# A change to a kernel

A Trainium2 kernel in Tile. Each change is traced through the code before it is run; then its result is given, and at the end why.

## The inputs

From the reference program:

~~~python
D_MODEL = 1024
BATCH = 1
SEQ = 1024
DEPTH = 2
GRID_W = 64
CTX_LEN = 256
HEAD_DIM = 64
ATTN_HEADS = (D_MODEL // 2) // HEAD_DIM
ATTN_KV_HEADS = 2
ATTN_WIDTH = ATTN_HEADS * HEAD_DIM
KV_WIDTH = ATTN_KV_HEADS * HEAD_DIM
Q_BLOCK = 128
ROPE_THETA = 10000.0
HG_DIM = 64
HG_HEADS = (D_MODEL // 4) // HG_DIM
HG_WIDTH = HG_HEADS * HG_DIM
HG_CHUNK = 64
F_MIN = 1e-30
FT_DIM = 64
FT_GROUPS = (D_MODEL // 4) // FT_DIM
FT_WIDTH = FT_GROUPS * FT_DIM
MIX_WIDTH = ATTN_WIDTH + HG_WIDTH + FT_WIDTH
PROJ_WIDTH = ATTN_WIDTH + 2 * KV_WIDTH + 5 * HG_WIDTH + FT_WIDTH
D_FF = 2816
CONV_W = 3
ALPHA = (2 * DEPTH) ** 0.25
BETA = (8 * DEPTH) ** -0.25
EPS = 1e-6
kernel_name = 'hymba_style_hgrn2_fnet_gqa_prefix_dit'
_drawn_inputs = setup_inputs
def setup_inputs(seed: int = 0) -> dict:
    key = jax.random.key(seed)
    ks = jax.random.split(key, 21)
    f32 = jnp.float32
    def nrm(k, shape, s):
        return jax.random.normal(k, shape, f32) * s
    return {
        'x': nrm(ks[0], (BATCH, SEQ, D_MODEL), 1.0),
        'c': nrm(ks[1], (BATCH, D_MODEL), 1.0),
        'ctx': nrm(ks[2], (BATCH, CTX_LEN, D_MODEL), 1.0),
        'c_ctx': nrm(ks[3], (D_MODEL,), 1.0),
        'w_ada': nrm(ks[4], (DEPTH, D_MODEL, 6 * D_MODEL), 0.5 * D_MODEL ** -0.5),
        'b_ada': nrm(ks[5], (DEPTH, 6 * D_MODEL), 0.02),
        'w_in': nrm(ks[6], (DEPTH, D_MODEL, PROJ_WIDTH), D_MODEL ** -0.5),
        'q_norm': 1.0 + nrm(ks[7], (DEPTH, HEAD_DIM), 0.02),
        'k_norm': 1.0 + nrm(ks[8], (DEPTH, HEAD_DIM), 0.02),
        'hg_lb': nrm(ks[9], (DEPTH, 2, HG_WIDTH), 0.5),
        'hg_norm': 1.0 + nrm(ks[10], (DEPTH, HG_DIM), 0.02),
        'ft_w': nrm(ks[11], (DEPTH, FT_GROUPS, FT_DIM, FT_DIM), FT_DIM ** -0.5),
        'w_out': nrm(ks[12], (DEPTH, MIX_WIDTH, D_MODEL), BETA * MIX_WIDTH ** -0.5),
        'ln1_g': 1.0 + nrm(ks[13], (DEPTH, D_MODEL), 0.02),
        'ln1_b': nrm(ks[14], (DEPTH, D_MODEL), 0.02),
        'w_up': nrm(ks[15], (DEPTH, D_MODEL, 2 * D_FF), D_MODEL ** -0.5),
        'conv_w': nrm(ks[16], (DEPTH, CONV_W, 2 * D_FF), CONV_W ** -0.5),
        'conv_b': nrm(ks[17], (DEPTH, 2 * D_FF), 0.02),
        'w_down': nrm(ks[18], (DEPTH, D_FF, D_MODEL), BETA * D_FF ** -0.5),
        'ln2_g': 1.0 + nrm(ks[19], (DEPTH, D_MODEL), 0.02),
        'ln2_b': nrm(ks[20], (DEPTH, D_MODEL), 0.02),
    }
def setup_inputs(seed=0):
    import zlib
    import numpy as np
    out = dict(_drawn_inputs(seed))
    spreads = {}
    factors = {'ctx': 8.0,
     'c_ctx': 8.0,
     'b_ada': 5.413,
     'q_norm': 8.0,
     'k_norm': 8.0,
     'hg_lb': 8.0,
     'hg_norm': 30.217,
     'conv_b': 8.0}
    for name, (base, spread) in spreads.items():
        noise = np.random.default_rng([zlib.crc32(name.encode()), seed]).standard_normal(out[name].shape)
        drawn = base * np.exp(spread * noise) if base else spread * noise
        out[name] = __import__('jax').numpy.asarray(drawn.astype(out[name].dtype))
    for name, factor in factors.items():
        out[name] = (out[name] * factor).astype(out[name].dtype)
    return out
~~~

## The kernel

This version passes the check below. Parts that the changes do not touch are left out, as marked.

~~~python
from contextlib import ExitStack, nullcontext
from itertools import chain, product
import numpy as np
import concourse.bass as bass
import concourse.tile as tile
from concourse import mybir
from concourse.masks import make_identity
from concourse._compat import with_exitstack
F32 = mybir.dt.float32
F32R = mybir.dt.float32r
I32 = mybir.dt.int32
AF = mybir.ActivationFunctionType
ALU = mybir.AluOpType
AX = mybir.AxisListType
PSUM = bass.MemoryType.PSUM
P = 128
D = 1024
KD = D // P
SEQ = 1024
CTX = 256
T = CTX + SEQ
NT = T // P
NCT = CTX // P
DEPTH = 2
HD = 64
NH = 8
HG = 4
DFF = 2816
NJ = DFF // P
ALPHA = (2 * DEPTH) ** 0.25
EPS = 1e-6
F_MIN = 1e-30
GRID_W = 64
ROPE_THETA = 10000.0
# ... lines 35 to 41 stand in the diff
P_BUFS = {512: 10, 256: 5}
AHEAD = {"qk": 50, "max": 50, "exp": 0, "pt": 0, "split": 0, "pv": 0}
SIDE = {"p1": (0, 0), "ft": (0, 0), "hg": (0, 0)}
C_Q, C_KV, C_HQ, C_HI, C_FF, C_FB, C_HG, C_FT = 0, 512, 768, 1024, 1280, 1536, 1792, 2048
def shape_constants():
    f32 = np.float32
    nf = HD // 4
    inv = np.power(f32(ROPE_THETA), -np.arange(nf, dtype=f32) / f32(nf)).astype(f32)
    tok = np.arange(SEQ)
    cos, sin = [], []
    for pos in (tok // GRID_W, tok % GRID_W):
        ang = (pos.astype(f32)[:, None] * inv).astype(f32)
        co, si = np.cos(ang).astype(f32), np.sin(ang).astype(f32)
        cos += [co, co]
        sin += [-si, si]
    out = {"k_cos": np.concatenate(cos, 1), "k_sin": np.concatenate(sin, 1)}
    for nm, n in (("x", SEQ), ("c", CTX)):
        h = n // 2
        nrm = 1.0 / np.sqrt(n * HD)
        a = 2 * np.pi * ((np.arange(h)[:, None] * np.arange(h)[None, :]) % n) / n
        out[f"k_ct_{nm}"] = (np.cos(a) * nrm).astype(f32)
        out[f"k_st_{nm}"] = (np.sin(a) * nrm).astype(f32)
        out[f"k_alt_{nm}"] = (np.where(np.arange(h) % 2 == 0, nrm, -nrm)).astype(f32)[None, :]
    a = 2 * np.pi * ((np.arange(HD)[:, None] * np.arange(HD)[None, :]) % HD) / HD
    z = np.zeros((HD, HD))
    out["k_cd"] = np.block([[np.cos(a), z], [z, np.cos(a)]]).astype(f32)
    out["k_sd"] = np.block([[np.sin(a), z], [z, np.sin(a)]]).astype(f32)
    s, t = np.arange(P)[:, None], np.arange(32)[None, :]
    out["k_mask"] = np.stack([(((s % 32) >> v) == ((t >> v) ^ 1)) for v in range(5)], 1).astype(np.int32)
    return out
@with_exitstack
def hybrid_backbone_kernel(ctx: ExitStack, tc: tile.TileContext, A: dict, out: bass.AP):
    nc = tc.nc
    def pool(name, bufs=1, **kw):
        return tc.tile_pool(name=name, bufs=bufs, reuse_waits="tile", **kw)
    const = ctx.enter_context(pool("const"))
    wp = ctx.enter_context(pool("wp"))
    sm = ctx.enter_context(pool("sm", 2))
    def ahead(what):
        return tc.high_priority(offset=AHEAD[what]) if AHEAD[what] else nullcontext()
    def f32(ap):
        return ap.bitcast(F32)
    def scratch(name, shape, dt=F32):
        return tc.dram_tile(shape, dt, name=name)
    ident = const.tile([P, P], F32, name="ident")
    make_identity(nc, ident)
    identr = const.tile([P, P], F32R, name="identr")
    nc.scalar.copy(identr, ident)
    zcol = const.tile([P, KD], F32, name="zcol")
    nc.vector.memset(zcol, 0.0)
    mhalf = const.tile([P, KD], F32, name="mhalf")
    nc.vector.memset(mhalf, -0.5)
    def rsqrt(o, x, eps):
        nc.gpsimd.tensor_scalar(out=o, in0=x, scalar1=eps, scalar2=None, op0=ALU.add)
        nc.gpsimd.tensor_tensor(out=o, in0=o, in1=mhalf[:, 0:o.shape[-1]], op=ALU.pow)
    def w_raw(src, shape, rp=None, nraw=2, tag="raw"):
        raw = (rp or wp).tile([P, 1024], F32, tag=tag, bufs=nraw, name="raw")
        v = raw.rearrange("p (a b) -> p a b", a=shape[0])
        nc.sync.dma_start(out=v, in_=src)
        return raw, v
    def w_split(src, shape, hp=None, tag="", bufs=3, eng=None, rp=None, nraw=2):
        raw, _ = w_raw(src, shape, rp, nraw)
        hp = hp or wp
        hi = hp.tile([P, 1024], F32R, tag="whi" + tag, bufs=bufs, name="whi")
        lo = hp.tile([P, 1024], F32R, tag="wlo" + tag, bufs=bufs, name="wlo")
        nc.scalar.copy(hi, raw)
        (eng or nc.gpsimd).tensor_tensor(out=lo, in0=raw, in1=f32(hi), op=ALU.subtract)
        return tuple(t.rearrange("p (a b) -> p a b", a=shape[0]) for t in (hi, lo))
    def w_stream(units):
        ahead = [w_split(*units[0])]
        for n in range(len(units)):
            if n + 1 < len(units):
                ahead.append(w_split(*units[n + 1]))
            yield ahead.pop(0)
    def mm3(o, a, b, start, stop):
# ... lines 117 to 153 left out
    def condition_columns(pp):
# ... lines 155 to 157 left out
        nc.scalar.activation(out=scol[:, :, 0], in_=cols["ccol"], func=AF.Silu)
        nc.scalar.activation(out=scol[:, :, 1], in_=cols["cccol"], func=AF.Silu)
    def parameter_columns(pp):
# ... lines 161 to 179 left out
        nc.scalar.activation(out=lbt, in_=lbt, func=AF.Exp)
        nc.vector.tensor_tensor(out=lb, in0=lbt[:, 0:4], in1=lbt[:, 4:8], op=ALU.add)
        nc.vector.reciprocal(out=lb, in_=lb)
        nc.vector.tensor_tensor(out=lb, in0=lb, in1=lbt[:, 4:8], op=ALU.mult)
        nc.vector.tensor_scalar(out=omlb, in0=lb, scalar1=-1.0, scalar2=1.0, op0=ALU.mult, op1=ALU.add)
# ... lines 185 to 187 left out
    def ada(l, i, u, rp, nraw, tag, bank):
        acc = psu([P, 256], "pada", bank)
        wsrc = A["w_ada"][l].rearrange("k (i g u n) -> i u k g n", i=3, g=4, u=2)
        for k in range(KD):
            _, raw = w_raw(wsrc[i, u, k * P:(k + 1) * P], (4, 256), rp, nraw, tag)
            for g in range(4):
                nc.tensor.matmul(acc[32 * g:32 * g + 32, :], lhsT=scol[:, k, :], rhs=raw[:, g, :],
# ... lines 195 to 203 left out
        nc.vector.tensor_tensor(out=row, in0=acc, in1=bias, op=ALU.add)
        dst = ada_d[l].rearrange("s (i g u n) -> i u s g n", i=3, g=4, u=2)
        for g in range(4):
            nc.sync.dma_start(out=dst[i, u, :, g, :], in_=row[32 * g:32 * g + 2, :])
# ... lines 208 to 219 left out
    def mod_cols(l, which, ln, s):
# ... lines 221 to 229 left out
        nc.vector.tensor_tensor(out=b, in0=bb, in1=a, op=ALU.mult)
        nc.vector.tensor_tensor(out=b, in0=b, in1=sh, op=ALU.add)
        nc.vector.tensor_tensor(out=a, in0=a, in1=g, op=ALU.mult)
# ... lines 233 to 239 left out
    def put_T(yt, dst, c0, pp, bufs=2, tag="u"):
        for half in range(2):
            t = transposed(yt, half, tag)
            st = pp.tile([P, 4, P], F32, tag="stT", bufs=bufs, name="stT")
            if half:
                nc.vector.tensor_copy(st, t.rearrange("p (q n) -> p q n", q=4))
            else:
                nc.scalar.copy(st, t.rearrange("p (q n) -> p q n", q=4))
            nc.sync.dma_start(
                out=dst[half * 512:(half + 1) * 512, c0:c0 + P].rearrange("(q p) n -> p q n", p=P), in_=st
            )
    def modulate(hi, lo, raw, src, cols, eng):
        a, b = cols
        nc.vector.tensor_scalar(out=raw, in0=src, scalar1=a, scalar2=b, op0=ALU.mult, op1=ALU.add)
        nc.scalar.copy(hi, raw)
# ... lines 255 to 264 left out
    BLK = [(0, CTX), (CTX, 512), (CTX + 512, 512)]
# ... lines 266 to 290 left out
    def project_xs(ww, hT, use, tiles, acc_tile, stages):
        wv = [next(ww), next(ww)]
        for i in tiles:
            b, o = blk_of(i)
            acc = acc_tile([P, 256], "pxs")
            for k in range(KD):
                w = wv[k // 4]
                mm3(acc, (hT[b][0][:, k, o:o + P], hT[b][1][:, k, o:o + P]),
                    (w[0][:, k % 4, :], w[1][:, k % 4, :]), k == 0, k == KD - 1)
            stages.push(use(i, acc))
            yield 2.7
    def project_ws(ww, hT, dst, blks, acc_tile, st, stages, block_first=False, keep=None):
        wv = {}
        for x, y in product(blks, range(2)) if block_first else product(range(2), blks):
            b, cc = (x, y) if block_first else (y, x)
            if cc not in wv:
                wv[cc] = next(ww)
            wh, wl = wv[cc]
            o, n = BLK[b]
            acc = acc_tile([P, 512], "pws")
            for k in range(KD):
                mm3(acc[:, 0:n], (wh[:, k, :], wl[:, k, :]), (hT[b][0][:, k, :], hT[b][1][:, k, :]),
# ... lines 313 to 315 left out
            t = st.tile([P, 512], F32, tag="ev", bufs=2, name="ev")
            if keep:
                keep(t[:, 0:n], acc[:, 0:n], cc)
            elif cc % 2:
                nc.vector.tensor_copy(t[:, 0:n], acc[:, 0:n])
            else:
                nc.scalar.copy(t[:, 0:n], acc[:, 0:n])
            nc.sync.dma_start(out=dst[cc, :, o:o + n], in_=t[:, 0:n])
            stages.push(None)
            yield 2.5e-3 * n
    def project_qkv(l, ww, hT, st, S, bg, tiles):
        xs_tiles = [i for i in tiles if l == 0 or i >= NCT]
        gq = st.tile([P, 2, HD], F32, name="gq")
        nc.sync.dma_start(out=gq[:, 0, :], in_=A["q_norm"][l, :].partition_broadcast(P))
        nc.sync.dma_start(out=gq[:, 1, :], in_=A["k_norm"][l, :].partition_broadcast(P))
        nc.vector.tensor_scalar(out=gq[:, 1, :], in0=gq[:, 1, :], scalar1=8.0, scalar2=None, op0=ALU.mult)
        def norm_rope(i, acc, nh, gi, tab):
            w = nh * HD
            av = acc.rearrange("p (h c) -> p h c", h=nh)
            sq = st.tile([P, 256], F32, tag="sq", bufs=1, name="sq")
            sv = sq[:, 0:w].rearrange("p (h c) -> p h c", h=nh)
            nc.scalar.activation(out=sv, in_=av, func=AF.Square)
            ss = st.tile([P, 4], F32, tag="ss", bufs=4, name="ss")
            nc.vector.tensor_reduce(out=ss[:, 0:nh], in_=sv, axis=AX.X, op=ALU.add)
            rsqrt(ss[:, 0:nh], ss[:, 0:nh], 64 * EPS)
            qa = st.tile([P, 256], F32, tag="qa", bufs=3, name="qa")
            qav = qa[:, 0:w].rearrange("p (h c) -> p h c", h=nh)
            if i < NCT:
                nc.vector.tensor_tensor(out=qav, in0=av, in1=gq[:, gi, None, :].to_broadcast([P, nh, HD]), op=ALU.mult)
            else:
                x = i - NCT
                qb = st.tile([P, 256], F32, tag="qb", bufs=2, name="qb")
                nc.vector.tensor_tensor(out=qav, in0=av, in1=tab[:, x, 0, None, :].to_broadcast([P, nh, HD]), op=ALU.mult)
                q5 = acc.rearrange("p (h a r f) -> p h a r f", h=nh, a=2, r=2)
                b5 = qb[:, 0:w].rearrange("p (h a r f) -> p h a r f", h=nh, a=2, r=2)
                s5 = tab[:, x, 1, :].rearrange("p (a r f) -> p a r f", a=2, r=2)
                for r in range(2):
                    nc.vector.tensor_tensor(
                        out=b5[:, :, :, r, :], in0=q5[:, :, :, 1 - r, :],
                        in1=s5[:, None, :, r, :].to_broadcast([P, nh, 2, 16]), op=ALU.mult)
                nc.vector.tensor_tensor(out=qa[:, 0:w], in0=qa[:, 0:w], in1=qb[:, 0:w], op=ALU.add)
            yield
            nc.vector.tensor_tensor(out=qav, in0=qav, in1=ss[:, 0:nh, None].to_broadcast([P, nh, HD]), op=ALU.mult)
            return qav
        def rope_table(gi, nm):
            tab = st.tile([P, SEQ // P, 2, HD], F32, tag="ropeg", bufs=2, name=nm)
            nc.sync.dma_start(out=tab[:, :, 0, :], in_=A["k_cos"].rearrange("(i p) c -> p i c", p=P))
            nc.sync.dma_start(out=tab[:, :, 1, :], in_=A["k_sin"].rearrange("(i p) c -> p i c", p=P))
            nc.gpsimd.tensor_tensor(
                out=tab[:, :, 0, :], in0=tab[:, :, 0, :],
                in1=gq[:, gi, None, :].to_broadcast([P, SEQ // P, HD]), op=ALU.mult)
            gv = gq[:, gi, :].rearrange("p (a r f) -> p a r f", a=2, r=2)
            tv = tab.rearrange("p i w (a r f) -> p i w a r f", a=2, r=2)
            for r in range(2):
                nc.gpsimd.tensor_tensor(
                    out=tv[:, :, 1, :, r, :], in0=tv[:, :, 1, :, r, :],
                    in1=gv[:, None, :, 1 - r, :].to_broadcast([P, SEQ // P, 2, 16]), op=ALU.mult)
            return tab
        KT, V = S["KT"], S["V"]
        ktab, qtab = rope_table(1, "ktab"), rope_table(0, "qtab")
        def started(g):
            next(g)
            return g
        def use_kv(i, acc):
            vv = acc[:, 128:256].rearrange("p (h c) -> p h c", h=2)
            nc.scalar.copy(V[:, i, :, 0, :], vv)
            nc.scalar.copy(V[:, i, :, 2, :], vv)
            nc.vector.tensor_tensor(out=V[:, i, :, 1, :], in0=vv, in1=f32(V[:, i, :, 0, :]), op=ALU.subtract)
            kr = yield from norm_rope(i, acc[:, 0:128], 2, 1, ktab)
            k3 = st.tile([P, 2, 3, HD], F32R, tag="k3", bufs=4, name="k3")
            nc.scalar.copy(k3[:, :, 0, :], kr)
            nc.vector.tensor_tensor(out=k3[:, :, 1, :], in0=kr, in1=f32(k3[:, :, 0, :]), op=ALU.subtract)
            nc.scalar.copy(k3[:, :, 2, :], kr)
            yield
            t = psu([P, 4, P], "pkt", "d")
            for h in range(2):
                for w in range(2):
                    nc.tensor.transpose(t[:, 2 * h + w, :].bitcast(F32R),
                                        in_=k3[:, h, w:w + 2, :].rearrange("p a c -> p (a c)"), identity=identr)
            nc.vector.tensor_copy(KT[:, :, i * P:(i + 1) * P], t)
        def use_q(half, i, acc):
            qr = yield from norm_rope(i, acc, 4, 0, qtab)
            s2 = st.tile([P, 4, 2, HD], F32R, tag="s2", bufs=4, name="s2")
            nc.scalar.copy(s2[:, :, 0, :], qr)
            nc.gpsimd.tensor_tensor(out=s2[:, :, 1, :], in0=qr, in1=f32(s2[:, :, 0, :]), op=ALU.subtract)
            yield
            t = psu([P, 4, P], "pqt", "d")
            for h in range(4):
                nc.tensor.transpose(t[:, h, :].bitcast(F32R), in_=s2[:, h, :, :].rearrange("p a c -> p (a c)"),
                                    identity=identr)
            qt = st.tile([P, 4, P], F32R, tag="qt", bufs=2, name="qt")
            nc.scalar.copy(qt, t)
            nc.sync.dma_start(out=S["QT"][i][:, 4 * half:4 * half + 4, :], in_=f32(qt))
        def forget(d):
            def keep(t, acc, cc):
                nc.scalar.activation(out=t, in_=acc, func=AF.Sigmoid)
                if l > 0:
                    lb, omlb = lbs
                    x = 2 * d + cc
                    nc.vector.tensor_scalar(out=t, in0=t, scalar1=omlb[:, x:x + 1], scalar2=lb[:, x:x + 1],
                                            op0=ALU.mult, op1=ALU.add)
                nc.vector.tensor_scalar(out=t, in0=t, scalar1=F_MIN, scalar2=None, op0=ALU.max)
            return keep
        def silu(t, acc, cc):
            nc.scalar.activation(out=t, in_=acc, func=AF.Sigmoid)
            nc.vector.tensor_tensor(out=t, in0=t, in1=acc, op=ALU.mult)
        stages = Stages()
        ws = lambda name, blks, keep: project_ws(ww, hT, S[name], blks, psu, st, stages, False, keep)
        xs = lambda use, tl: project_xs(ww, hT, lambda i, acc: started(use(i, acc)), tl, psu, stages)
        if l > 0:
            for _ in project_ws(ww, hT, S["hq"], (2, 1), psu, st, stages, True, silu):
                next(bg, None)
        for part in (xs(use_kv, tiles), xs(lambda i, acc: use_q(0, i, acc), xs_tiles),
                     xs(lambda i, acc: use_q(1, i, acc), xs_tiles), ws("sf", (0, 1, 2), forget(0)),
                     ws("sb", (0, 1, 2), forget(1))) + (() if l else (ws("hq", (0, 1, 2), silu),)):
            for _ in part:
                next(bg, None)
        stages.flush()
    def project_rest(l, ww, hT, st, S, psn):
        xs_tiles = range(NT) if l == 0 else range(NCT, NT)
# ... lines 436 to 449 stand in the diff
    def attention(l, S, ap, psn, finished):
        KT, V = S["KT"], S["V"]
        units = [(i, pr) for i in TILES if l == 0 or i >= NCT for pr in range(NH // 2)]
        state = {}
        def keys(i):
            return NCT if i < NCT else NT
        def score(i, pr):
            nk = keys(i)
            segs = [(s, min(512, nk * P - s)) for s in range(0, nk * P, 512)]
            ns = len(segs)
            if pr == 0:
                qt = ap.tile([P, NH, P], F32R, tag="qt", bufs=1, name="qt")
                nc.gpsimd.dma_start(out=qt, in_=S["QT"][i])
                su = ap.tile([P, NH, 3], F32, tag="su", bufs=2, name="su")
                state["q", i] = qt, su
            qt, su = state["q", i]
            kv = pr // 2
            ps2 = []
            for h in (2 * pr, 2 * pr + 1):
                mx = ap.tile([P, 4], F32, tag="mx", bufs=4, name="mx")
                sc, p = [], []
                for j, (s0, n) in enumerate(segs):
                    t = psn.tile([P, 512], F32, tag="s", bufs=3, name="ps_s")
                    with ahead("qk"):
                        nc.tensor.matmul(t[:, 0:n], lhsT=qt[:, h, :], rhs=KT[:, 2 * kv + 1, s0:s0 + n], start=True, stop=False)
                        nc.tensor.matmul(t[:, 0:n], lhsT=qt[:, h, :], rhs=KT[:, 2 * kv, s0:s0 + n], start=False, stop=True)
                    with ahead("max"):
                        nc.vector.tensor_reduce(out=mx[:, j:j + 1], in_=t[:, 0:n], axis=AX.X, op=ALU.max)
                    sc.append(t)
                with ahead("max"):
                    nc.vector.tensor_reduce(out=mx[:, 3:4], in_=mx[:, 0:ns], axis=AX.X, op=ALU.max, negate=True)
                for j, (s0, n) in enumerate(segs):
                    t = ap.tile([P, n], F32, tag=f"p{n}", bufs=P_BUFS[n], name="p")
                    with ahead("exp"):
                        nc.scalar.activation(out=t, in_=sc[j][:, 0:n], func=AF.Exp, bias=mx[:, 3:4],
                                             accum_out=su[:, h, j:j + 1])
                    p += [t[:, c:c + P] for c in range(0, n, P)]
                ps2.append(p)
                yield 0.84e-3 * nk * P
            state["p", i, pr] = ps2
            if pr == NH // 2 - 1:
                rs = ap.tile([P, NH], F32, tag="rs", bufs=2, name="rs")
                nc.vector.tensor_reduce(out=rs, in_=su[:, :, 0:ns], axis=AX.X, op=ALU.add)
                nc.vector.reciprocal(out=rs, in_=rs)
                t = psn.tile([P, 512], F32, tag="g", bufs=2, name="ps_rs")
                nc.tensor.transpose(t[0:NH, 0:P], in_=rs, identity=ident)
                rt = ap.tile([NH, P], F32, tag="rst", bufs=2, name="rst")
                nc.vector.tensor_copy(rt, t[0:NH, 0:P])
                nc.sync.dma_start(out=S["rs"][:, i * P:(i + 1) * P], in_=rt)
        def value(i, pr):
            nk = keys(i)
            kv = pr // 2
            ps2 = state.pop(("p", i, pr))
            o = psn.tile([P, 256], F32, tag="o", bufs=1, name="ps_o")
            for s2 in range(nk // 2):
                t = psn.tile([P, 2, 2, P], F32, tag="pt", bufs=2, name="ps_t")
                with ahead("pt"):
                    for ss in range(2):
                        for h in range(2):
                            nc.tensor.transpose(t[:, ss, h, :], in_=ps2[h][2 * s2 + ss], identity=ident)
                ph = ap.tile([P, 2, 256], F32R, tag="ph", bufs=2, name="ph")
                pl = ap.tile([P, 2, 256], F32R, tag="pl", bufs=2, name="pl")
                tv = t.rearrange("p s h n -> p s (h n)")
                with ahead("split"):
                    nc.scalar.copy(ph, tv)
                    nc.vector.tensor_tensor(out=pl, in0=tv, in1=f32(ph), op=ALU.subtract)
                with ahead("pv"):
                    for ss in range(2):
                        s = 2 * s2 + ss
                        nc.tensor.matmul(o, lhsT=V[:, s, kv, 1:3, :].rearrange("p a c -> p (a c)"), rhs=pl[:, ss, :],
                                         start=(s == 0), stop=False)
                        nc.tensor.matmul(o, lhsT=V[:, s, kv, 0:2, :].rearrange("p a c -> p (a c)"), rhs=ph[:, ss, :],
                                         start=False, stop=(s == nk - 1))
                yield 0.88
            oa = ap.tile([HD, 256], F32, tag="oa", bufs=1, name="oa")
            ob = ap.tile([HD, 256], F32, tag="ob", bufs=2, name="ob")
            nc.scalar.copy(oa, o[64:128, :])
            nc.vector.tensor_tensor(out=ob, in0=o[0:64, :], in1=oa, op=ALU.add)
            nc.sync.dma_start(
                out=S["mixA"][pr * P:(pr + 1) * P, i * P:(i + 1) * P].rearrange("(h v) n -> v h n", v=HD),
# ... lines 530 to 567 left out
    def fourier(l, S, fp, psn, stream):
# ... lines 569 to 595 left out
        for i in range(2):
            f = fp.tile([P, SEQ], F32, tag="f", bufs=2, name="f")
            nc.sync.dma_start(out=f[:, 0:n], in_=S["ft"][i, :, off:off + n])
# ... lines 599 to 609 left out
            nc.vector.tensor_scalar(out=altc[:, i, 2:3], in0=altc[:, i, 2:3], scalar1=fe[:, h:h + 1], scalar2=nrm,
                                    op0=ALU.add, op1=ALU.mult)
            for e, src in ((0, fe), (1, fo)):
# ... lines 613 to 616 left out
                nc.scalar.copy(at[:, 0:nk, e, i * P:(i + 1) * P], t[:, 0:h].rearrange("p (k c) -> p k c", c=P))
# ... lines 618 to 626 left out
        for e, c in ((0, "ct"), (1, "st")):
# ... lines 628 to 630 left out
        for i in range(2):
# ... lines 632 to 636 left out
            nc.scalar.copy(qs[:, 0:h], q[:, 0:h])
# ... lines 638 to 647 left out
            nc.sync.dma_start(out=S["mixF"][i * P:(i + 1) * P, off:off + n], in_=res[:, i, 0:n])
            yield 2.0
    def recurrence(l, S, gp2, gp, psum):
# ... lines 651 to 658 left out
        nc.vector.tensor_scalar(out=ghg, in0=ghg, scalar1=8.0, scalar2=None, op0=ALU.mult)
# ... lines 660 to 663 left out
        stz = [[gp2.tile([P, 2, P], F32, name=f"st{d}{b}") for b in range(2)] for d in range(2)]
# ... lines 665 to 675 left out
        def advance(st, first, tot, u, i):
            nst = stz[st][i % 2]
            old = stz[st][(i + 1) % 2]
            for c in range(2):
                for r in range(2):
# ... lines 681 to 683 left out
                    else:
                        nc.vector.scalar_tensor_tensor(out=nst[b, c, b], in0=old[b, c, b], scalar=tot[b, c:c + 1],
                                                       in1=u(c, r), op0=ALU.mult, op1=ALU.add)
# ... lines 687 to 689 left out
        def load_gates(b):
# ... lines 691 to 693 left out
            for d, t in ((0, sgc[:, 0]), (1, sgc[:, 1]), ("q", qc)):
                if t is not None:
                    nc.sync.dma_start(out=t[:, :, 0:n],
                                      in_=S["hq" if d == "q" else ("sf", "sb")[d]][:, :, o:o + n].rearrange("c p n -> p c n"))
            gates[b] = sgc, qc
        def pair_steps(i):
# ... lines 700 to 704 left out
            nc.sync.dma_start(out=vt, in_=S["hv"][i:i + 2].rearrange("i p c -> p i c"))
            q = qc[:, :, o:o + 2 * P] if need_o else None
            W = gp.tile([P, 4, 2, 2 * P], F32, tag="W", bufs=2, name="W")
            nc.vector.tensor_scalar(out=W[:, 2:4], in0=sg, scalar1=-1.0, scalar2=1.0, op0=ALU.mult, op1=ALU.add)
            tv = sg.rearrange("p d c (b r) -> p d c b r", r=2)
            if need_o:
                kc = gp.tile([P, 2, 2 * P], F32, tag="kc", bufs=2, name="kc")
                nc.gpsimd.tensor_tensor(out=kc, in0=W[:, 2], in1=W[:, 3], op=ALU.add)
                for d in range(2):
                    nc.gpsimd.tensor_tensor(out=W[:, d], in0=q, in1=sg[:, d], op=ALU.mult)
# ... lines 715 to 717 left out
                for e, t in enumerate(scores(lambda p, c, o: kc[p, c, o:o + 32], 32, lambda p, c, o: q[p, c, o:o + 32])):
                    nc.scalar.copy(near[:, e], t)
                yield 0.6
            for v in range(NLEV):
# ... lines 722 to 724 left out
                if need_o:
                    if h < 32:
                        kc = gp.tile([P, 2, 2 * P], F32, tag="kc", bufs=2, name="kc")
                        k5 = kc.rearrange("p c (b r h) -> p c b r h", r=2, h=h)
                        for r in range(2):
                            nc.scalar.copy(k5[:, :, :, r, :], W5[:, 2 + r, :, :, r, :])
# ... lines 731 to 740 left out
                    for e, t in enumerate(ts):
# ... lines 742 to 745 left out
                        elif h == 32:
                            nc.scalar.copy(next_[:, e], t)
                        else:
                            for b in (0, 64):
                                nc.scalar.copy(at[b:b + 64, e, :, :, 64 - b:128 - b], t[b:b + 64])
                    if h == 32:
                        for b in range(0, P, 32):
                            for src, o in ((near, b), (next_, b ^ 32)):
                                nc.vector.tensor_copy(at[b:b + 32, :, :, :, o:o + 32], src[b:b + 32])
                    yield 0.6
                for (w, side, d) in ((0, 1, 0), (1, 0, 1), (3, 1, 1), (2, 0, 0)):
                    if w < 2 and not need_o:
                        continue
                    eng = nc.vector if w == 0 else nc.gpsimd
                    w5 = W5[:, w, :, :, side, :]
                    eng.tensor_tensor(out=w5, in0=w5, in1=tv[:, d, :, :, 1 - side, None].to_broadcast([P, 2, nb, h]), op=ALU.mult)
                tot = gp.tile([P, 2, 2, P], F32, tag="tot", bufs=3, name="tot")
                nc.vector.tensor_tensor(out=tot[:, :, :, 0:nb], in0=tv[:, :, :, :, 0], in1=tv[:, :, :, :, 1], op=ALU.mult)
                if nb > 2:
                    tv = tot[:, :, :, 0:nb].rearrange("p d c (b r) -> p d c b r", r=2)
                yield 0.2
            if need_o:
                nc.scalar.copy(a2all[:, :, i * P:(i + 2) * P], W[:, 1])
            for x in range(2):
                xs = slice(x * P, (x + 1) * P)
                t = pg([P, 4, P], "pkt")
                for d in range(2):
                    for c in range(2):
                        nc.tensor.transpose(t[:, 2 * d + c, :], in_=W[:, 2 + d, c, xs], identity=ident)
                kt = gp.tile([P, 4, P], F32, tag="kt", bufs=1, name="kt")
                nc.scalar.copy(kt, t)
                yield 0.6
                if need_o:
                    t = pg([P, HG, HD], "po")
                    st = stf[0]
                    for c in range(2):
                        if st is not None:
                            nc.tensor.matmul(t[:, 2 * c:2 * c + 2, :], lhsT=W[:, 0, c, xs], rhs=st[:, c, :],
                                             start=True, stop=False)
                        for e in range(2):
                            hh = 2 * c + e
                            nc.tensor.matmul(t[:, hh, :], lhsT=at[:, e, x, c, :], rhs=vt[:, x, hh * HD:(hh + 1) * HD],
                                             start=(st is None), stop=(st is None or e == 1))
                    nc.scalar.copy(opart[:, i + x, :], t.rearrange("p h c -> p (h c)"))
                t = pg([P, 2, 2, P], "pu2")
                for d in range(2):
                    for c in range(2):
                        nc.tensor.matmul(t[:, d, c, :], lhsT=kt[:, 2 * d + c, :], rhs=vt[:, x, c * P:(c + 1) * P],
                                         start=True, stop=True)
                stf[0] = advance(0, stf[0] is None, tot[:, 0, :, x], lambda c, r: t[64 * r:64 * r + 64, 0, c, 64 * r:64 * r + 64],
                                 i + x)
                for r in range(2):
                    pb = slice(64 * r, 64 * r + 64)
                    nc.scalar.copy(ub[pb, i + x], t[pb, 1, :, pb])
                nc.vector.tensor_copy(totb[:, i + x, :], tot[:, 1, :, x])
                yield 2.1
        waiting = list(range(0, NT, 2))
        live = []
        while live or waiting:
            if waiting and (not live or len(live) < 2 and live[-1][1] >= HG_STAGGER):
                i = waiting.pop(0)
                if blk_of(i)[0] not in gates:
                    load_gates(blk_of(i)[0])
                live.append([pair_steps(i), 0.0])
            for g in list(live):
                c = next(g[0], None)
                if c is None:
                    live.remove(g)
                else:
                    g[1] += c
                    yield c
        stb = [None, 0]
        def back_head(i):
            gt = None
            if l == 0 or i >= NCT:
# ... lines 821 to 827 stand in the diff
                        nc.tensor.matmul(t[:, 2 * c:2 * c + 2, :], lhsT=a2all[:, c, i * P:(i + 1) * P], rhs=stb[0][:, c, :],
                                         start=True, stop=True)
                    nc.vector.tensor_tensor(out=opart[:, i, :], in0=opart[:, i, :], in1=t.rearrange("p h c -> p (h c)"), op=ALU.add)
            stb[0] = advance(1, stb[0] is None, totb[:, i, :], lambda c, r: ub[64 * r:64 * r + 64, i, c, :], stb[1])
            stb[1] += 1
            if gt is not None:
                ov = opart[:, i, :].rearrange("p (h c) -> p h c", h=HG)
                sq = gp2.tile([P, HG, HD], F32, tag="sq", bufs=2, name="sq")
                nc.scalar.activation(out=sq, in_=ov, func=AF.Square)
                ss = gp2.tile([P, HG], F32, tag="ss", bufs=2, name="ss")
                nc.vector.tensor_reduce(out=ss, in_=sq, axis=AX.X, op=ALU.add)
                rsqrt(ss, ss, 64 * EPS)
                for hh in range(HG):
                    nc.vector.scalar_tensor_tensor(out=ov[:, hh, :], in0=ov[:, hh, :], scalar=ss[:, hh:hh + 1], in1=ghg,
                                                   op0=ALU.mult, op1=ALU.mult)
                nc.gpsimd.tensor_tensor(out=gt, in0=gt, in1=opart[:, i, :], op=ALU.mult)
            return gt
        def back_tail(gt, hi, lo):
            t = pg([P, 2, P], "pr")
            for c in range(2):
                nc.tensor.transpose(t[:, c, :], in_=gt[:, c * P:(c + 1) * P], identity=ident)
            nc.scalar.copy(hi, t)
            nc.vector.tensor_tensor(out=lo, in0=t, in1=f32(hi), op=ALU.subtract)
        S["back"] = back_head, back_tail
    def bcast_row(pp, src, nm, tag, scale=None):
        t = pp.tile([P, D], F32, tag=tag, bufs=1, name=nm)
        nc.sync.dma_start(out=t, in_=src.partition_broadcast(P))
        if scale is not None:
            nc.scalar.mul(t, t, scale)
        return t
    def post_half(pp, r, acc, half, g, bufs=2):
        sl = slice(half * 512, half * 512 + 512)
        tmp = pp.tile([P, 512], F32, tag="tmp", bufs=bufs, name="tmp")
        nc.vector.tensor_tensor(out=tmp, in0=acc, in1=g[:, sl], op=ALU.mult)
        nc.vector.tensor_tensor(out=r[:, sl], in0=r[:, sl], in1=tmp, op=ALU.add)
    def load_resid(pp, src, ga, ba, bufs=4, after=None, engs=None):
        r = pp.tile([P, D], F32, tag="r", bufs=bufs, name="r")
        if after is not None:
            nc.scalar.copy(r[:, 0:1], after)
        nc.sync.dma_start(out=r, in_=src)
        if ga is None:
            nc.scalar.mul(r, r, ALPHA)
        else:
            e0, e1 = engs or (nc.gpsimd, nc.gpsimd)
            e0.tensor_tensor(out=r, in0=r, in1=ga, op=ALU.mult)
            e1.tensor_tensor(out=r, in0=r, in1=ba, op=ALU.add)
        return r
    def run(steps):
        for _ in steps:
            pass
    def normalise(pp, r, bn=None):
        run(normalise_steps(pp, r, bn))
    def normalise_steps(pp, r, bn=None, after=None):
        if bn is None:
            bn = pp.tile([P, 2, 6], F32, tag="bn", bufs=3, name="bn")
            for half in range(2):
                nc.vector.bn_stats(out=bn[:, half, :], in_=r[:, half * 512:half * 512 + 512])
        mv = pp.tile([P, 2], F32, tag="mv", bufs=3, name="mv")
        nc.vector.bn_aggr(out=mv, in_=bn.rearrange("p a b -> p (a b)"))
        rstd = pp.tile([P, 1], F32, tag="rstd", bufs=3, name="rstd")
        rsqrt(rstd, mv[:, 1:2], EPS)
        yield
        nb = pp.tile([P, 1], F32, tag="nb", bufs=3, name="nb")
        if after is not None:
            nc.scalar.copy(nb, after())
        nc.vector.tensor_scalar(out=nb, in0=mv[:, 0:1], scalar1=rstd, scalar2=-1.0, op0=ALU.mult, op1=ALU.mult)
        nc.scalar.activation(out=r, in_=r, func=AF.Identity, scale=rstd, bias=nb)
    def out_tile(l, i, S, pa, late, wo, src, y1, yT):
        cs = slice(i * P, (i + 1) * P)
        head, tail = S["back"]
        gt = head(i)
        if src is None:
            return
        mr = pa.tile([P, 6, P], F32, tag="mr", bufs=2, name="mr")
        nc.sync.dma_start(out=mr[:, 4:6, :], in_=S["mixF"][:, cs].rearrange("(k p) n -> p k n", p=P))
        nc.sync.dma_start(out=mr[:, 0:4, :], in_=S["mixA"][:, cs].rearrange("(k p) n -> p k n", p=P))
        rb = pa.tile([P, 4, P], F32, tag="rb", bufs=1, name="rb")
        rsrc = S["rs"].rearrange("(k e) n -> e k n", e=2)
        for e in range(2):
            nc.sync.dma_start(out=rb[64 * e:64 * e + 64], in_=rsrc[e][:, cs].partition_broadcast(64))
        nc.vector.tensor_tensor(out=mr[:, 0:4, :], in0=mr[:, 0:4, :], in1=rb, op=ALU.mult)
        mh = pa.tile([P, KD, P], F32R, tag="mh", bufs=2, name="mh")
        ml = pa.tile([P, KD, P], F32R, tag="ml", bufs=2, name="ml")
        nc.scalar.copy(mh[:, 0:6, :], mr)
        nc.vector.tensor_tensor(out=ml[:, 0:6, :], in0=mr, in1=f32(mh[:, 0:6, :]), op=ALU.subtract)
        yield
        tail(gt, mh[:, 6:8, :], ml[:, 6:8, :])
# ... lines 915 to 959 left out
    def conv(l, j, part, o, u):
        n = o.shape[-1]
        c = part * NJ + j
        nc.scalar.activation(out=o, in_=u[:, 1:1 + n], func=AF.Identity,
                             scale=convw[l][1][:, c:c + 1], bias=convb[l][:, c:c + 1])
        for tap in (0, 2):
            nc.vector.scalar_tensor_tensor(out=o, in0=u[:, tap:tap + n], scalar=convw[l][tap][:, c:c + 1], in1=o,
                                           op0=ALU.mult, op1=ALU.add)
    def ffn_up(l, blk, fp, h, w, deferred):
        n = blk[4]
        actr = fp.tile([P, NJ, n], F32, tag="actr", bufs=1, name="actr")
        for j in range(NJ):
# ... lines 972 to 977 left out
            nc.scalar.activation(out=cv[1], in_=cv[1], func=AF.Silu)
            nc.vector.tensor_tensor(out=actr[:, j, :], in0=cv[0], in1=cv[1], op=ALU.mult)
        return actr
    HALF = SEQ // 2
    def h_pair(hp, nm):
        return tuple(hp.tile([P, 4, HALF], F32R, name=nm + x) for x in "hl")
    def load_quarter(rp, yT, t0, k, cols, tag, bufs, eng=None):
# ... lines 985 to 987 left out
        if eng is nc.scalar:
            nc.scalar.activation(out=r, in_=r, func=AF.Identity, scale=a, bias=b)
        else:
            nc.vector.tensor_scalar(out=r, in0=r, scalar1=a, scalar2=b, op0=ALU.mult, op1=ALU.add)
        return r
    def split_to(pair, k, src, eng):
        hi, lo = (t[:, k, :] for t in pair)
        nc.scalar.copy(hi, src)
# ... lines 996 to 1014 left out
    def up_product(w, b, bank):
        acc = psu([P, HALF], "pu", bank)
        for k in range(4):
            mm3(acc, tuple(t[:, k, :] for t in w), tuple(t[:, k, :] for t in b), k == 0, k == 3)
        return acc
    def up_early(l, j, h, rp, tag, parked):
# ... lines 1021 to 1023 left out
        nc.scalar.copy(p1, up_product(wa, h["B11"], "u"))
# ... lines 1025 to 1028 left out
    def up_weights(l, fp):
# ... lines 1030 to 1045 left out
        def splits(todo):
            for n, (j, nm) in enumerate(todo):
# ... lines 1048 to 1053 left out
                nc.scalar.copy(hi, src)
# ... lines 1055 to 1058 left out
    def up_all(l, fp, todo, ws, h, parked, act, bg):
# ... lines 1060 to 1065 left out
        def add(o, x, y, op=ALU.add):
            nc.vector.tensor_tensor(out=o, in0=x, in1=y, op=op)
        def gate(j):
            for t0 in (HALF, 0):
                cv = []
                for part in (1, 0):
                    o = fp.tile([P, HALF], F32, tag=f"cv{part}", bufs=2, name=f"cv{part}")
                    conv(l, j, part, o, U[part][:, t0:t0 + HALF + 2])
                    if part:
                        nc.scalar.activation(out=o, in_=o, func=AF.Silu)
                    cv.append(o)
                nc.vector.tensor_tensor(out=cv[1], in0=cv[1], in1=cv[0], op=ALU.mult)
                nc.sync.dma_start(out=act[j, :, t0:t0 + HALF], in_=cv[1])
        for j, a, b in todo:
# ... lines 1080 to 1092 left out
            if a == "A11":
                nc.scalar.copy(p1, t)
            for o, dst, x, y, op, after in sums:
                if o not in got and all(n in got for n in (x, y) + after):
                    add(dst, got[x], got[y], op)
                    got[o] = dst
# ... lines 1099 to 1102 left out
            if a == ORDER[-1][0]:
                if j < NJ - 1:
                    gate(j)
        return lambda: gate(NJ - 1)
# ... lines 1107 to 1110 left out
    def down_operands(l, f1, f2, f3, act):
# ... lines 1112 to 1152 left out
        def split(pool_a, tag, bufs, src, eng):
            hi, lo = (pool_a.tile([P, 1024], F32R, tag=t + tag, bufs=bufs, name=t)[:, 0:src.shape[-1]] for t in ("whi", "wlo"))
            nc.scalar.copy(hi, src)
# ... lines 1156 to 1162 left out
    def down_all(l, fp, fa, ops, ready, y1, rows, finish, deferred, halfway):
# ... lines 1164 to 1166 left out
        def add(o, x, y, op=ALU.add):
# ... lines 1168 to 1172 left out
        def post(i, cs, eng, direct=False):
            for half, c in enumerate(cs):
                if c is not None:
# ... lines 1176 to 1179 left out
                    eng.tensor_tensor(out=o, in0=c, in1=rows()[2][:, sl], op=ALU.mult)
# ... lines 1181 to 1183 left out
        def combine(p, m, c):
            later, earlier = NCT + 4 + m, NCT + m
            if p == "P1":
                nc.scalar.copy(p1[m], c)
# ... lines 1188 to 1251 left out
    def ffn_down(l, blk, fp, fx, act, w, y1, rows, finish):
# ... lines 1253 to 1258 left out
        for half in range(2):
            accs = [psu([P, 512], "pd", "d") for _ in range(nt)]
            tail = []
            for j2 in range(NJ // 2):
                wd = w(A["w_down"][l, j2 * 256:(j2 + 1) * 256, half * 512:half * 512 + 512].rearrange(
                    "(k p) c -> p k c", p=P), (2, 512))
                for jj in range(2):
# ... lines 1266 to 1268 left out
                    nc.scalar.copy(ah, act(j))
# ... lines 1270 to 1291 left out
    def first_tiles(hT, mcols, pp):
        for i in range(NT):
# ... lines 1294 to 1298 left out
            for half in range(2):
                t = transposed(xt, half)
                for q in range(4):
                    k = 4 * half + q
                    v = t[:, q * P:(q + 1) * P]
                    if half:
                        nc.scalar.activation(out=raw[:, k, :], in_=v, func=AF.Identity, scale=a[:, k:k + 1], bias=c[:, k:k + 1])
                    else:
                        nc.vector.tensor_scalar(out=raw[:, k, :], in0=v, scalar1=a[:, k:k + 1], scalar2=c[:, k:k + 1],
                                                op0=ALU.mult, op1=ALU.add)
            hi, lo = (t[:, :, o:o + P] for t in hT[b])
            nc.scalar.copy(hi, raw)
# ... lines 1311 to 1322 left out
    for l in range(DEPTH):
        last = l == DEPTH - 1
        streams = (0, 1) if l == 0 else (0,)
        S = {
            "hq": scratch(f"hq{l}", [2, P, T]), "sf": scratch(f"sf{l}", [2, P, T]), "sb": scratch(f"sb{l}", [2, P, T]),
            "ft": scratch(f"ft{l}", [2, P, T]), "hv": scratch(f"hv{l}", [NT, P, 256]), "gate": scratch(f"gate{l}", [NT, P, 256]),
# ... lines 1329 to 1332 left out
        ww = w_stream((hqu if l else []) + [u for c0 in (C_KV, C_Q, C_Q + 256) for u in xs_units(l, c0)] + ws_units(l, C_FF)
# ... lines 1334 to 1337 left out
        hTp = hs.enter_context(pool(f"hT{l}", side=side_a))
        att_s = ExitStack()
        kvp = att_s.enter_context(pool(f"kv{l}", side=side_b))
        S["KT"] = kvp.tile([P, 4, T], F32R, name="KT")
        S["V"] = kvp.tile([P, NT, 2, 3, HD], F32R, name="V")
        with pool(f"p1a{l}", side=side_a) as st:
            if l == 0:
                hT = [hT_tiles(hTp, b) for b in range(len(BLK))]
                bg = chain(first_tiles(hT, mcols, st), ada_all(0, [(i, u) for i in (1, 2) for u in range(2)], st, 4, "araw"))
                for _ in range(NCT + 1):
                    next(bg)
            else:
                hT = [hT_tiles(hTp, 0), hT_tiles(hTp, 1), hT2]
                bg = groups(2, chain(*(load_hT(hT[b], st, xT, b, mcols[1 if b == 0 else 0]) for b in (1, 0))))
            project_qkv(l, ww, hT, st, S, bg, list(range(NT)) if l == 0 else X1T + X0T + CT)
# ... lines 1353 to 1359 left out
        att = attention(l, S, ap, psn, finished)
        att_total = 8 * 32.0 + (24.0 if l == 0 else 0.0)
        with pool(f"p1b{l}", side=side_a) as st:
            interleave(att, project_rest(l, ww, hT, st, S, psn), att_total * P1_SHARE, 131.0 if l == 0 else 95.0, SIDE["p1"])
# ... lines 1364 to 1375 left out
        with pool(f"ftp{l}", side=side_a) as fp:
            for g in streams:
                interleave(att, fourier(l, S, fp, psn, g), att_total * FT_SHARE, 24.0, SIDE["ft"])
# ... lines 1379 to 1383 left out
        rec = recurrence(l, S, gp2, gp, psum)
        interleave(att, rec, att_total * HG_SHARE, 60.0 if l == 0 else 55.0, SIDE["hg"])
# ... lines 1386 to 1388 left out
        gens = [out_tile(l, i, S, p3a, late, wo, resid(i) if l == 0 or i >= NCT else None, y1, yT) for i in TILES]
# ... lines 1390 to 1466 left out
        with pool(f"ffw{l}", side=side_a) as fw, pool(f"ffn{l}", side=side_a) as fp:
# ... lines 1468 to 1478 left out
            def finish(i, r, bn, after=None):
# ... lines 1480 to 1484 left out
                def scale_and_store():
                    for eng, sl in ((nc.gpsimd, slice(0, 384)), (nc.vector, slice(384, D))):
                        eng.tensor_tensor(out=r[:, sl], in0=r[:, sl], in1=row["go"][:, sl], op=ALU.mult)
# ... lines 1488 to 1495 left out
            xs, hs2 = ExitStack(), ExitStack()
            f3.append(xs.enter_context(pool(f"dn3{l}", side=side_a)))
            blk = (1, 0, CTX, 0, CTX)
            hc = []
            def halfway():
                xs.close()
# ... lines 1502 to 1540 left out
~~~

## The check

Each version is built for the chip and then run in the instruction-level simulator with its race detector on. The run must end, and the outputs must be finite and agree with the reference within bounds. A version can fail by a data race, a semaphore race, a deadlock, NaN or inf, wrong values, a read of memory that it has not written, or a refusal by the build. The simulator fills memory that was never written with NaN and refuses most reads of bytes that still belong to an earlier tile. Tile gives a tile its slot at its first write; tiles of one tag take their slots in the order in which the code first writes them, while other ready work may be reordered; a deadlock over slots is found when the kernel is built.

## Change 1, to the kernel above

~~~diff
--- before.py
+++ after.py
@@ -35,7 +35,7 @@
 NLEV = 7
 P1_SHARE = 0.45
 FT_SHARE = 0.03
-HG_SHARE = 0.5
+HG_SHARE = 0.3
 HG_STAGGER = 4.0
 P3_FILL = 10.0
 EARLY = 6
@@ -436,14 +436,21 @@
         stages = Stages()
         def acc_tile(shape, nm):
             return psn.tile(shape, F32, tag="g", bufs=2, name=nm)
-        def keep(dst):
+        def keep(dst, silu):
             def use(i, acc):
-                t = st.tile([P, 512], F32, tag="ev", bufs=2, name="ev")
-                nc.scalar.copy(t[:, 0:256], acc)
-                nc.sync.dma_start(out=dst[i], in_=t[:, 0:256])
+                t = st.tile([P, 512], F32, tag="ev", bufs=2, name="ev")[:, 0:256]
+                if silu:
+                    nc.vector.tensor_scalar(out=t, in0=acc, scalar1=-80.0, scalar2=None, op0=ALU.max)
+                    nc.scalar.activation(out=t, in_=t, func=AF.Exp, scale=-1.0)
+                    nc.vector.tensor_scalar(out=t, in0=t, scalar1=1.0, scalar2=None, op0=ALU.add)
+                    nc.vector.reciprocal(out=t, in_=t)
+                    nc.vector.tensor_tensor(out=t, in0=t, in1=acc, op=ALU.mult)
+                else:
+                    nc.scalar.copy(t, acc)
+                nc.sync.dma_start(out=dst[i], in_=t)
             return use
         ws = lambda name, blks: project_ws(ww, hT, S[name], blks, acc_tile, st, stages)
-        xs = lambda name, tiles: project_xs(ww, hT, keep(S[name]), tiles, acc_tile, stages)
+        xs = lambda name, tiles: project_xs(ww, hT, keep(S[name], name == "gate"), tiles, acc_tile, stages)
         yield from xs("gate", xs_tiles)
         yield from xs("hv", range(NT))
         yield from ws("ft", (0, 1, 2) if l == 0 else (1, 2))
@@ -821,7 +828,6 @@
                 gt = gp2.tile([P, 256], F32, tag="gt", bufs=3, name="gt")
                 nc.scalar.copy(gt[:, 0:1], opart[:, NT - 1, 0:1])
                 nc.sync.dma_start(out=gt, in_=S["gate"][i])
-                nc.scalar.activation(out=gt, in_=gt, func=AF.Silu)
                 if stb[0] is not None:
                     t = pg([P, HG, HD], "pob")
                     for c in range(2):
~~~

### Trace

1. Hunks in order.
- `HG_SHARE` goes from 0.5 to 0.3. It scales the attention budget passed to `interleave(att, rec, att_total * HG_SHARE, ...)`.
- `keep` in `project_rest` gains `silu`. The work tile is still tag "ev", [P,512] F32, bufs 2, now sliced at once to [P,256]. The gate branch issues max, Exp, add, reciprocal and multiply, reading `acc` (PSUM tag "g", bufs 2) twice. `xs` passes `name == "gate"`.
- `back_head` drops the in-place Silu on `gt` (tag "gt", bufs 3).

2. Algebra of the gate branch. With m = max(x, -80), the lines form exp(-m), then 1 + exp(-m), then its reciprocal, then times `acc`.
- x = 3: exp(-3) = 0.0498, the sum is 1.0498, the reciprocal 0.9526, and the product 2.858, which is silu(3).
- x = 0: 1, 2, 0.5, giving 0.
- x = -3: 20.09, 21.09, 0.0474, giving -0.142.
The last multiply uses the unclamped `acc`, as silu requires.

3. Can Exp overflow? The largest argument is 80, and e^80 is about 5.5e34, below the fp32 limit of 3.4e38. Its reciprocal is about 1.8e-35, still above the smallest normal number, 1.2e-38. For x = -100 the product is about -1.8e-33 where the true value is about -4e-42, and both vanish beside the bounds. For x = +100 Exp gives almost 0, the sum is 1 and the result is x. No inf times 0 arises. The lines `scalar1=-80.0` with `op0=ALU.max` rule out NaN here.

4. Accuracy of Exp. The Trainium skill's ScalarE page gives a measured maximum of 165 ULP for exp on [1,2), and 187 computed over [-10,10]. That is about 2e-5 relative, and it enters the sigmoid scaled by 1 minus sigmoid. The softmax in `score` already uses `AF.Exp` in this kernel. An error of this size is small beside what a transformer output bound normally allows, although the bound itself is not printed.

5. Operand legality.
- The first `tensor_scalar` on Vector reads PSUM and writes SBUF, F32 on both sides.
- The Scalar Exp is SBUF to SBUF, in place, with immediate scale.
- The add and the reciprocal are SBUF only.
- The last `tensor_tensor` has `in0=t` in SBUF and `in1=acc` in PSUM. The skill's PSUM page allows at most one PSUM tensor input on VectorE, and there is exactly one.
No GpSimd instruction touches `acc`. Shapes are [P,256] throughout, because `acc_tile([P, 256], "pxs")` is 256 wide and `[:, 0:256]` matches it.

6. Is `t` wholly written before each read? The max writes all 256 columns, and each later instruction reads and rewrites those same columns. The DMA `out=dst[i], in_=t` sends exactly 256 columns to `S["gate"][i]`, a [P,256] block of `[NT, P, 256]`. Columns 256 to 511 are neither written nor read in this use. All instructions are in-place elementwise over identical ranges, so no offset overlap occurs.

7. Ordering between engines. Max (Vector), Exp (Scalar), add, reciprocal and multiply (Vector), then a sync DMA form one chain through `t`. Nothing is inside a critical section, and every access goes through a tracked tile, so each edge gets a wait. The same holds for the Vector neighbours add and reciprocal on one engine: they depend on each other through `t`, and the tracker sees that read-after-write.

8. Slots of "g" and "ev". At l = 0 there are ten gate tiles, `range(NT)`; at l = 1 there are eight.
- Tile 0: `acc` takes g slot 0 and `t` takes ev slot 0.
- Tile 1: g1, ev1.
- Tile 2: at l = 1 g0 again after tile 0's multiply, and ev0 after tile 0's DMA.
- Last tile: the same alternation, then "hv" continues it.
Attention's `ps_rs` shares tag "g". Its release needs only `nc.vector.tensor_copy(rt, ...)`.
Could the longer hold of `acc` close a cycle? The multiply needs the Exp of its own `t`, and that needs only its own max. No instruction in the chain needs a later "g" or "ev" tile. Attention instructions placed ahead on Scalar depend on tags "s", "mx" and "p", whose producers do not need this `acc`'s successor. For its slot a "g" tile waits on earlier users of the tag, so these waits point backwards.

9. PSUM banks. Tag "g" tiles are padded to a bank each, so the new Vector reads meet PE writes only in other tiles. Within one tile, reads follow the last `mm3` with `stop`. Vector and Scalar no longer both touch this `acc`: only Vector reads it for gate tiles.

10. The lambda and the name `silu`. In `project_rest` it is a local parameter, separate from `silu(t, acc, cc)` inside `project_qkv`. `name == "gate"` is True for `xs("gate", xs_tiles)` and False for `xs("hv", range(NT))`, so `hv` stays a plain copy. `ws("ft", ...)` does not use `keep`. `use` still returns None, and `stages.push(None)` already occurs in `project_ws`.

11. Reader side. `gt` gets one column by `nc.scalar.copy`, then the whole tile by DMA from `S["gate"][i]`, then `nc.gpsimd.tensor_tensor(out=gt, in0=gt, in1=opart[:, i, :])`. The removed activation carried a dependency on the DMA. The multiply reads `gt` itself, so its own wait covers the DMA. Silu is applied exactly once: in `keep`, and no longer in `back_head`. For l = 1, `xs_tiles` is 2 to 9, and `back_head` loads only where `l == 0 or i >= NCT`, the same set. No other printed line reads "gate".

12. `HG_SHARE`. Summing the printed yields at l = 1: a unit costs 2 x 0.84e-3 x 1280 = 2.15 plus 5 x 0.88 = 4.4, so 6.55, and 32 units come to about 210. Budgets were 256 x 0.98 = 251 and are now 256 x 0.78 = 200. Attention may therefore be unfinished after the recurrence where it could have been exhausted before. Would `out_tile` then read `S["mixA"]` or `S["rs"]` before the code writes them? The driver and `interleave` are left out. The printed `finished` argument of `attention`, with `P3_FILL` and the per-tile list `gens`, points to a phase that goes on drawing attention, but no printed line proves it. This stays open.

13. Weighing. The arithmetic, operands, slots and the removed activation all close. The riskiest new access is the second PSUM read, `in1=acc` in the multiply after the Exp. It closes on the tile's tracked lifetime and on the chain through `t`. The remaining risk is the smaller share leaving attention for the hidden output phase. If that phase did not drain it, the first failure would be a read of unwritten `mixA`. The forecast is a pass.

Verdict before the run: it passes the check (chance of passing: 86 in 100).

### Result

The version passed the check.

## Why change 1 passed

A near version produced NaN or inf:

~~~text
NonfiniteError: dt.float32@pxs_3061_set:[[256, 128], [1, 256]]_acted has 3 nonfinite elements, 0.0091552734375%
~~~

From that version to this one:

~~~diff
--- before.py
+++ after.py
@@ -441,5 +441,6 @@
                 t = st.tile([P, 512], F32, tag="ev", bufs=2, name="ev")[:, 0:256]
                 if silu:
-                    nc.scalar.activation(out=t, in_=acc, func=AF.Exp, scale=-1.0)
+                    nc.vector.tensor_scalar(out=t, in0=acc, scalar1=-80.0, scalar2=None, op0=ALU.max)
+                    nc.scalar.activation(out=t, in_=t, func=AF.Exp, scale=-1.0)
                     nc.vector.tensor_scalar(out=t, in0=t, scalar1=1.0, scalar2=None, op0=ALU.add)
                     nc.vector.reciprocal(out=t, in_=t)
~~~

The weakest place is the Exp in the gate branch. It computes exp(-x) of a raw projection, and in fp32 that exceeds the largest finite number, about 3.4e38, once x falls below about -88.7.

`nc.vector.tensor_scalar(out=t, in0=acc, scalar1=-80.0, scalar2=None, op0=ALU.max)` keeps the argument at or below 80, so Exp stays at or below about 5.5e34 and the reciprocal at or above about 1.8e-35. The last multiply still takes the unclamped `acc`, so the clamp only moves results that are already negligible.

The near version lacks that line. Its message names a [128, 256] result of an activation on a `pxs` tile, with 3 nonfinite elements. 3 of 32768 is 0.0091552734375%, so a handful of gate values were below the overflow point. The tile name and the lines that differ place the fault at the Exp; that the values were inf follows from the arithmetic, since the message says only nonfinite.

The deciding rule is fp32 range, applied to the code; the message confirms that the inputs reach it. The reciprocal of inf might have given a harmless zero afterwards, but the check stops at the intermediate value; what the chip would do was not run.

The moved silu is applied exactly once, and `gt` is still waited for by its own Pool multiply.

The trace in hindsight. The forecast was right. Step 3 decided it: it tested Exp for overflow and closed it with the -80 clamp, using correct figures.

Step 9 is false in "Vector and Scalar no longer both touch this `acc`": before the change only `nc.scalar.copy(t[:, 0:256], acc)` read it. Step 8 is unsupported in "Last tile: the same alternation" for tag "g": `ps_rs` of the interleaved attention takes slots of that tag too, so strict alternation is not assured. Step 6 is false in "All instructions are in-place": the max reads `acc` and writes `t`, and only the four instructions after it work in place on `t`. No overlap follows from that, since the two are separate tiles.

Step 12 rested on the left-out driver and `interleave`; its sums, 210 against 251 and 200, recount correctly. The pass settles that the smaller `HG_SHARE` left no unwritten read in this run, and that the loose accuracy argument of step 4 meets the bound.

To carry over. When a library sigmoid or silu is rewritten as exp(-x), add and reciprocal, check that the exponent's argument is bounded below fp32 overflow for the scaled inputs, since the checker rejects a nonfinite intermediate, and check that the final multiply still uses the unclamped value.
